# A change to a kernel

A Trainium2 kernel in Tile for eight cores. Each change is traced through the code before it is run; then its result is given, and at the end why.

## The inputs

From the reference program:

~~~python
D_MODEL = 1024
BATCH = 1
SEQ = 512
DEPTH = 2
N_META = 16
N_MIXERS = 2
EXPAND = 2
D_INNER = EXPAND * D_MODEL
RMS_EPS = 1e-6
N_RWKV_LAYERS = (DEPTH + 1) // 2
N_MLA_LAYERS = DEPTH // 2
RWKV_HEAD = 64
RWKV_HEADS = D_INNER // RWKV_HEAD
DECAY_LORA = 64
AAA_LORA = 64
RWKV_WIDTHS = (D_INNER, D_INNER, D_INNER, D_INNER, DECAY_LORA, AAA_LORA)
N_LERP = len(RWKV_WIDTHS)
RWKV_IN = sum(RWKV_WIDTHS)
GN_EPS = 64e-5
MLA_HEADS = 16
QK_NOPE = 128
QK_ROPE = 64
V_HEAD = 128
Q_LORA = 512
KV_LORA = 256
MLA_IN = Q_LORA + KV_LORA + QK_ROPE + D_INNER
ROPE_THETA = 10000.0
Q_BLOCK = 128
kernel_name = "hybrid_rwkv7_mla_meta_sandwich"
_drawn_inputs = setup_float32
def setup_float32(seed: int = 0) -> dict:
    key = jax.random.key(0)
    ks = jax.random.split(key, 24)
    f32 = jnp.float32
    nrm = lambda k, shape, s: jax.random.normal(k, shape, f32) * s
    NR, NM = N_RWKV_LAYERS, N_MLA_LAYERS
    return {
        "x": nrm(ks[0], (BATCH, SEQ, D_MODEL), 1.0),
        "meta_tokens": nrm(ks[1], (N_META, D_MODEL), 1.0),
        "norm_pre": 1.0 + nrm(ks[2], (DEPTH, D_MODEL), 0.02),
        "norm_post": 1.0 + nrm(ks[3], (DEPTH, D_MODEL), 0.02),
        "rwkv_mu": jax.random.uniform(ks[4], (NR, N_LERP, D_MODEL), f32),
        "rwkv_w_in": nrm(ks[5], (NR, D_MODEL, RWKV_IN), D_MODEL ** -0.5),
        "rwkv_w0": -2.0 + nrm(ks[6], (NR, D_INNER), 0.5),
        "rwkv_w2": nrm(ks[7], (NR, DECAY_LORA, D_INNER), 0.5 * DECAY_LORA ** -0.5),
        "rwkv_a0": nrm(ks[8], (NR, D_INNER), 0.1),
        "rwkv_a2": nrm(ks[9], (NR, AAA_LORA, D_INNER), 0.5 * AAA_LORA ** -0.5),
        "rwkv_k_k": 0.85 + nrm(ks[10], (NR, D_INNER), 0.05),
        "rwkv_k_a": 1.0 + nrm(ks[11], (NR, D_INNER), 0.05),
        "rwkv_r_k": nrm(ks[12], (NR, D_INNER), 0.1),
        "rwkv_ln_w": 1.0 + nrm(ks[13], (NR, D_INNER), 0.02),
        "rwkv_ln_b": nrm(ks[14], (NR, D_INNER), 0.02),
        "rwkv_w_out": nrm(ks[15], (NR, D_INNER, D_MODEL), D_INNER ** -0.5),
        "mla_w_in": nrm(ks[16], (NM, D_MODEL, MLA_IN), D_MODEL ** -0.5),
        "mla_q_norm": 1.0 + nrm(ks[17], (NM, Q_LORA), 0.02),
        "mla_w_q_up": nrm(ks[18], (NM, Q_LORA, MLA_HEADS * (QK_NOPE + QK_ROPE)), Q_LORA ** -0.5),
        "mla_kv_norm": 1.0 + nrm(ks[19], (NM, KV_LORA), 0.02),
        "mla_w_kv_up": nrm(ks[20], (NM, KV_LORA, MLA_HEADS * (QK_NOPE + V_HEAD)), KV_LORA ** -0.5),
        "mla_w_out": nrm(ks[21], (NM, D_INNER, D_MODEL), D_INNER ** -0.5),
    }
def setup_float32(seed=0):
    import zlib
    import numpy as np
    out = dict(_drawn_inputs(seed))
    spreads = {}
    factors = {'rwkv_k_k': 3.247,
     'rwkv_ln_w': 2.969,
     'mla_q_norm': 5.321,
     'mla_kv_norm': 3.479,
     'rwkv_ln_b': 3.634}
    for name, (base, spread) in spreads.items():
        noise = np.random.default_rng([zlib.crc32(name.encode()), seed]).standard_normal(out[name].shape)
        drawn = base * np.exp(spread * noise) if base else spread * noise
        out[name] = __import__('jax').numpy.asarray(drawn.astype(out[name].dtype))
    for name, factor in factors.items():
        out[name] = (out[name] * factor).astype(out[name].dtype)
    return out
def setup_inputs():
    return {k: jnp.asarray(v).astype(jnp.bfloat16) for k, v in setup_float32(0).items()}
~~~

## The kernel

This version passes the check below. Parts that the changes do not touch are left out, as marked.

~~~python
import math
import numpy as np
import ml_dtypes
import concourse.bass as bass
import concourse.tile as tile
from concourse import mybir
F = mybir.dt.float32
B = mybir.dt.bfloat16
U16 = mybir.dt.uint16
A = mybir.AluOpType
AF = mybir.ActivationFunctionType
AX = mybir.AxisListType
GROUPS = [list(range(8))]
S8 = ("core_a", "core_b", "hbm")
def input_shard_spec():
    return {
        "rwkv_w0": (None, S8),
        "rwkv_w2": (None, None, S8),
        "rwkv_a0": (None, S8),
        "rwkv_a2": (None, None, S8),
        "rwkv_k_k": (None, S8),
        "rwkv_k_a": (None, S8),
# ... lines 23 to 28 left out
def _consts():
# ... lines 30 to 32 left out
    def add(name, a):
        nonlocal off
        cols[name] = (off, a.shape[1])
        parts.append(a.astype(np.float32))
        off += a.shape[1]
    i = np.arange(128)
    add("ident", np.eye(128))
    add("m2", np.concatenate([(i[None, :] > i[:, None]), (i[None, :] >= i[:, None])], axis=1))
    j = np.arange(64)
    i64 = i % 64
    for b in (1, 2, 4, 8, 16, 32):
        m = (i64[:, None] // (2 * b) == j[None, :] // (2 * b)) & ((i64[:, None] // b) % 2 == 1) & ((j[None, :] // b) % 2 == 0)
        if b == 1:
            mt = (i64[:, None] // 2 == j[None, :] // 2) & (i64[:, None] % 2 == 0) & (j[None, :] % 2 == 1)
            add("mb1", np.concatenate([m, mt], axis=1))
        else:
            add(f"mb{b}", m)
    bd = (i[:, None] // 64 == i[None, :] // 64).astype(np.float32)
    add("bd", bd)
    add("cen", np.eye(128) - bd / 64.0)
    add("i64", np.eye(128)[:, :64] + np.eye(128)[:, 64:])
    ncol1 = off
    add("cmask", np.where(i[:, None] >= i[None, :], 0.0, -1e30))
# ... lines 56 to 60 left out
    add("cosq", sc_ * np.tile(np.cos(ang), (4, 1)))
    add("sinq", sc_ * np.tile(np.concatenate([np.sin(ang), -np.sin(ang)], axis=0), (2, 1)))
    big = np.concatenate(parts, axis=1).astype(ml_dtypes.bfloat16)
    pk = np.zeros((8, 128, 4, 66), np.float32)
    for r in range(8):
        p = np.concatenate([2 * r + np.arange(2), 16 + 64 * r + np.arange(64)]).astype(np.float32)
        an = inv[:, None] * p[None, :]
        pk[r, :, 2] = np.tile(np.cos(an), (4, 1))
        pk[r, :, 3] = np.tile(np.concatenate([-np.sin(an), np.sin(an)], axis=0), (2, 1))
        for c in range(66):
            t = int(p[c])
            cur = 71 + t if t < 16 else t - 16 - 63 * r
            pk[r, cur, 0, c] = 1.0
            pk[r, cur, 1, c] -= 1.0
            if t > 0:
                t -= 1
                pk[r, 71 + t if t < 16 else t - 16 - 63 * r, 1, c] += 1.0
    return cols, ncol1, big, pk.astype(ml_dtypes.bfloat16).reshape(8 * 128, 264)
def kernel(tc: tile.TileContext, ins: dict, outs: list) -> None:
    nc = tc.nc
    V, SC, PE, PO, SY = nc.vector, nc.scalar, nc.tensor, nc.gpsimd, nc.sync
# ... lines 82 to 88 left out
    NC_ = big.shape[1]
    cst = cp.tile([128, NC_], B, name="cst")
    def C(name, lo=0, hi=None):
        o, w = cols[name]
        return cst[:, o + lo:o + (w if hi is None else hi)]
    ident = C("ident")
    es_r = ExitStack()
    pp_ = es_r.enter_context(tc.sbuf_pool(name="pp", bufs=1, side="right"))
    xo = pp_.tile([128, 1024], B, name="xo")
    selr = cp.tile([128, 264], B, name="selr")
    SY.dma_start(out=xo[0:71, :], in_=ins["x"][0, bass.ds(pid * 63, 71), :])
    SC.dma_start(out=xo[71:87, :], in_=ins["meta_tokens"][:, :])
    SY.dma_start(out=selr[:], in_=pkdram[bass.ds(pid * 128, 128), :])
    prow = cp.tile([128, 128], B, name="prow")
    prob = cp.tile([128, 128], B, name="prob")
    V.memset(prow[:], 0.0)
    V.memset(prob[:], 0.0)
    SC.dma_start(out=prow[48:64, :], in_=ins["norm_pre"][:, :].rearrange("s (k p) -> (s k) p", p=128))
    SC.dma_start(out=prow[0:48, :], in_=ins["rwkv_mu"][0].rearrange("s (k p) -> (s k) p", p=128))
    SC.dma_start(out=cst[:, 0:ncol1], in_=cdram[:, 0:ncol1])
    win = ins["rwkv_w_in"][0].rearrange("(k p) n -> p k n", p=128)
    wl = pp_.tile([128, 8, 128], B, name="wl")
    wsec = {s: pp_.tile([128, 8, 256], B, name=f"wsec{s}") for s in (3, 1, 0, 2)}
    SY.dma_start(out=wl[:], in_=win[:, :, 8192:8320])
    wa2 = pp_.tile([128, 2, 256], B, name="wa2")
# ... lines 114 to 124 left out
    hT = cp.tile([128, 8, 66], B, name="hT")
    ones_b = cp.tile([128, 128], B, name="ones_b")
    epsc = cp.tile([128, 1], F, name="epsc")
    V.memset(epsc[:], 1e-6)
    dummy = cp.tile([128, 1], F, name="dummy")
    krz = cp.tile([128, 2, 528], B, name="krz")
    mwin = ins["mla_w_in"][0].rearrange("(k p) n -> p k n", p=128)
    wqu = ins["mla_w_q_up"][0].rearrange("(k p) (h c) -> p k h c", p=128, h=2)
    wq = cp.tile([128, 4, 2, 128], B, name="wq")
    wqr = cp.tile([128, 4, 2, 64], B, name="wqr")
    perm = cp.tile([128, 2, 2, 32], B, name="perm")
    wkv = cp.tile([128, 2, 2, 256], B, name="wkv")
    pc = cp.tile([128, 116], F, name="pc")
    yt = cp.tile([128, 8, 2, 66], B, name="yt")
    with ExitStack() as p1:
        sp = p1.enter_context(tc.sbuf_pool(name="sp", bufs=1))
        ps = p1.enter_context(tc.psum_pool(name="ps", bufs=1))
        def pt(tag, bufs, shape=(128, 512), dt=F):
            return ps.tile(list(shape), dt, tag=tag, bufs=bufs, name=tag)
        pp = pt("ch", 7, (128, 128), B)
        PE.transpose(pp[:, 0:128], prow[:], ident)
        V.tensor_copy(out=pc[:, 14:78], in_=pp[:, 0:64])
        def late_params():
            pp = pt("ch", 7, (128, 128), B)
            PE.transpose(pp[:, 0:128], prob[:], ident)
            V.tensor_copy(out=pc[:, 0:14], in_=pp[:, 0:14])
            V.tensor_copy(out=pc[:, 78:84], in_=pp[:, 16:22])
            V.tensor_scalar(out=pc[:, 100:116], in0=pp[:, 22:38], scalar1=0.5, scalar2=None, op0=A.mult)
            V.tensor_scalar(out=pc[:, 84:88], in0=pc[:, 0:4], scalar1=0.5, scalar2=None, op0=A.mult)
            V.tensor_scalar(out=pc[:, 88:90], in0=pc[:, 6:8], scalar1=0.5, scalar2=None, op0=A.mult)
            V.tensor_scalar(out=pc[:, 90:92], in0=pc[:, 6:8], scalar1=-0.5, scalar2=1.0, op0=A.mult, op1=A.add)
            V.tensor_scalar(out=pc[:, 92:94], in0=pc[:, 4:6], scalar1=-1.0, scalar2=None, op0=A.mult)
            for m in range(2):
                V.tensor_scalar(out=rkb[:, m, :], in0=C("bd"), scalar1=pc[:, 8 + m:9 + m], scalar2=None, op0=A.mult)
        rkb = cp.tile([128, 2, 128], B, name="rkb")
        def col(i):
            return pc[:, i:i + 1]
        t2 = [sp.tile([128, 2, 4, 64], B, name=f"t2_{i}") for i in range(5)]
        ttf = [sp.tile([128, 4, 128], B, name=f"ttf_{i}") for i in range(4)]
        mt = [sp.tile([128, 2, 64], B, name=f"mt_{i}") for i in range(3)]
        iz = sp.tile([128, 4, 64], B, name="iz")
        ones = ones_b
        V.memset(ones[:], 1.0)
        SC.activation(out=dummy[:], in_=epsc[:], func=AF.Abs_reciprocal_sqrt)
        NR = 87
        ss = sp.tile([128, 2], F, name="ss")
        rs = sp.tile([128, 2], F, name="rs")
        scr = pp_.tile([128, 1024], B, tag="tm", bufs=3, name="scr")
        V.scalar_tensor_tensor(out=scr[0:NR, 0:512], in0=xo[0:NR, 0:512], scalar=1.0, in1=xo[0:NR, 0:512], op0=A.mult, op1=A.mult, accum_out=ss[0:NR, 0:1])
        SC.activation(out=scr[0:NR, 512:1024], in_=xo[0:NR, 512:1024], func=AF.Square, accum_out=ss[0:NR, 1:2])
        V.tensor_scalar(out=rs[0:NR, 0:1], in0=ss[0:NR, 0:1], scalar1=1.0 / 1024, scalar2=1e-6, op0=A.mult, op1=A.add)
        SC.activation(out=rs[0:NR, 1:2], in_=ss[0:NR, 1:2], func=AF.Abs_reciprocal_sqrt, bias=rs[0:NR, 0:1], scale=1.0 / 1024)
        dh = pp_.tile([128, 132], B, name="dh")
        dl = pp_.tile([128, 132], B, name="dl")
        V.tensor_scalar(out=dh[0:NR, :], in0=selr[0:NR, 0:132], scalar1=rs[0:NR, 1:2], scalar2=None, op0=A.mult)
        V.scalar_tensor_tensor(out=dl[0:NR, :], in0=selr[0:NR, 0:132], scalar=rs[0:NR, 1:2], in1=dh[0:NR, :], op0=A.mult, op1=A.subtract)
        uo = pp_.tile([128, 544], F, tag="lnk", bufs=2, name="uo")[:, 0:528].rearrange("p (k t) -> p k t", t=66)
        dxo = pp_.tile([128, 544], F, tag="lnk", bufs=2, name="dxo")[:, 0:528].rearrange("p (k t) -> p k t", t=66)
        for j, (k0, k1) in enumerate(((0, 3), (3, 6), (6, 8))):
            nk = k1 - k0
            pu = pt("ch", 7, (128, 3, 132))
            for k in range(k0, k1):
                PE.matmul(pu[:, k - k0, :], xo[0:NR, k * 128:(k + 1) * 128], dh[0:NR, :], start=True, stop=False)
                PE.matmul(pu[:, k - k0, :], xo[0:NR, k * 128:(k + 1) * 128], dl[0:NR, :], start=False, stop=True)
            pre = pc[:, 62 + k0:62 + k1].unsqueeze(2).to_broadcast([128, nk, 66])
            V.tensor_tensor(out=dxo[:, k0:k1, :], in0=pu[:, 0:nk, 66:132], in1=pre, op=A.mult)
            for k in range(k0, k1):
                SC.activation(out=uo[:, k, :], in_=pu[:, k - k0, 0:66], func=AF.Copy, scale=col(62 + k))
        def warm(k):
            pw_ = pt("ch", 7)
            for _ in range(k):
                PE.matmul(pw_[:], ident, cst[:, 0:512], start=True, stop=True)
        warm(16)
        XM = pp_.tile([128, 4, 8, 66], B, name="XM")
        XL = pp_.tile([128, 2, 8, 66], B, name="XL")
        LOM = pp_.tile([128, 66], B, name="LOM")
        XS = [pp_.tile([128, 8, 8, 66], B, name=f"XS{s}") for s in range(4)]
        LO = pp_.tile([128, 8, 66], B, name="LO")
        def mub(s):
            return pc[:, 14 + s * 8:22 + s * 8].unsqueeze(2).to_broadcast([128, 8, 66])
        def olerp(dst, s, act):
            tm = pp_.tile([128, 8, 66], F, tag="tm", bufs=3, name="tm")
            if act:
                for k in range(8):
                    SC.activation(out=tm[:, k, :], in_=dxo[:, k, :], func=AF.Copy, scale=col(14 + s * 8 + k))
            else:
                V.tensor_tensor(out=tm[:], in0=dxo, in1=mub(s), op=A.mult)
            V.tensor_tensor(out=dst, in0=tm[:], in1=uo, op=A.add)
        olerp(XM[:, 1], 1, False)
        olerp(XL[:, 0], 4, True)
        olerp(XL[:, 1], 5, False)
        pl = pt("ch", 7)
        for k in range(8):
            PE.matmul(pl[0:64, 0:66], wl[:, k, 0:64], XL[:, 0, k, :], start=(k == 0), stop=(k == 7))
        for k in range(8):
            PE.matmul(pl[64:128, 0:66], wl[:, k, 64:128], XL[:, 1, k, :], start=(k == 0), stop=(k == 7))
        olerp(XM[:, 0], 0, True)
        SC.activation(out=LOM[0:64, :], in_=pl[0:64, 0:66], func=AF.Tanh)
        SC.copy(out=LOM[64:128, :], in_=pl[64:128, 0:66])
        olerp(XM[:, 2], 2, False)
        olerp(XM[:, 3], 3, True)
        with tc.collective(replica_groups=GROUPS, shared_outs=[t[:] for t in XS] + [LO[:]], sems=6) as cc0:
            cc = cc0
            def send(i, dst, src):
                return cc.remote_dma_broadcast_einops(dst, src, remote_sem=cc.sems[i], repeat="R p f -> S p R f", local_sem=cc.sems[5])
            def send_x(i, s):
                return send(i, XS[s][:].rearrange("p r k t -> p r (k t)"), XM[:, s].rearrange("p k t -> p (k t)"))
            incs = [send_x(0, 1), send(1, LO[:], LOM[:]), send_x(2, 0), send_x(3, 2), send_x(4, 3)]
            for i, t in enumerate((XS[1], LO, XS[0], XS[2], XS[3])):
                cc.wait_inc(cc.sems[i], incs[i], acquire=[t[:]])
        for i in range(5):
            PO.tensor_copy(out=t2[i][:].rearrange("p a h t -> p (a h) t"), in_=C("i64").unsqueeze(1).to_broadcast([128, 8, 64]))
        for i in range(4):
            PO.memset(ttf[i][:], 0.0)
        PO.tensor_copy(out=iz[:, 0:2, :], in_=C("i64").unsqueeze(1).to_broadcast([128, 2, 64]))
        PO.memset(iz[:, 2:4, :], 0.0)
        late_params()
        for s_ in (2, 3):
            PO.tensor_copy(out=wsec[s_][0:1, :, 0:1], in_=XS[0][0:1, 0, :, 0:1])
            SY.dma_start(out=wsec[s_][:], in_=win[:, :, bass.ds(pid * 256 + 2048 * s_, 256)])
        for j in range(2):
            ph = pt("ch", 7, (128, 4, 66))
            for k in range(4):
                PE.matmul(ph[:, k, :], xo[0:NR, (4 * j + k) * 128:(4 * j + k + 1) * 128], selr[0:NR, 0:66], start=True, stop=True)
            SC.copy(out=hT[:, 4 * j:4 * j + 4, :], in_=ph[:])
        geps = sp.tile([128, 1], F, name="geps")
        PO.memset(geps[:], 64e-5)
        HALF = [
            dict(T0=0, NT=272, reg=[(0, 16, 0, 8, 0, 2), (16, 272, 0, 4, 2, 66)], segs=[(0, 1, 16), (16, 2, 128)]),
            dict(T0=272, NT=256, reg=[(0, 256, 4, 8, 2, 66)], segs=[(0, 2, 128)]),
        ]
        state = {}
        K0 = math.exp(-0.5) * 0.5
        D = [None, None]
        def proj_gen(hf):
            H = HALF[hf]
            NT = H["NT"]
            def ht(tag, shape, dt=B, bufs=2):
                return (sp if tag[:2] in ("AR", "Bt", "Kt", "vb", "bo", "gh", "ys", "fe", "fm") else pp_).tile(shape, dt, tag=tag, bufs=bufs, name=f"{tag}{hf}")
            def pmm(p, pairs):
                for (a, b, r0, r1, c0, c1) in H["reg"]:
                    for i, (w, x) in enumerate(pairs):
                        PE.matmul(p[:, a:b], w, x[:, r0:r1, c0:c1], start=(i == 0), stop=(i == len(pairs) - 1))
            def proj(s, m):
                p = pt("ch", 7)
                pmm(p, [(wsec[s][:, k, m * 128:(m + 1) * 128], XS[s][:, :, k, :]) for k in range(8)])
                return p
            def sg(t, o, nch, n):
                return t[:, :, o:o + nch * n].rearrange("p m (c n) -> p m c n", n=n)
# ... lines 274 to 303 left out
            for si, (o, nch, n) in enumerate(segs):
# ... lines 305 to 310 left out
                for m in range(2):
                    V.tensor_tensor(out=Ep[si][:, m, :, 1:n + 2], in0=cc[:, m], in1=cc[:, m, :, mid:mid + 1].to_broadcast([128, nch, n + 1]), op=A.subtract)
                SC.activation(out=En[si][:], in_=Ep[si][:, :, :, 2:n + 2], func=AF.Exp, scale=K0)
                SC.activation(out=fm[si][:], in_=Ep[si][:, :, :, 1], func=AF.Exp, scale=K0)
# ... lines 315 to 322 left out
            for m in range(2):
                p = proj(0, m)
                SC.copy(out=rr[:, m, 0:NT], in_=p[:, 0:NT])
                yield
            for m in range(2):
                p = proj(2, m)
                SC.copy(out=vb[:, m, 0:NT], in_=p[:, 0:NT])
                yield
            tg = ht("thw", [128, 2, 272], F)
# ... lines 332 to 341 left out
            for m in range(2):
                V.tensor_scalar(out=km[:, m, 0:NT], in0=tha[:, m, 0:NT], scalar1=col(88 + m), scalar2=col(90 + m), op0=A.mult, op1=A.add)
            PO.tensor_tensor(out=kp[:, :, 0:NT], in0=kp[:, :, 0:NT], in1=km[:, :, 0:NT], op=A.mult)
            AR = [ht(f"AR_{n}", [128, 2, nch, 2, n], bufs=2) for si, (o, nch, n) in enumerate(segs)]
            Bt = [ht(f"Bt_{n}", [128, 2, nch, n], bufs=2) for si, (o, nch, n) in enumerate(segs)]
            Kt = [ht(f"Kt_{n}", [128, 2, nch, n], bufs=2) for si, (o, nch, n) in enumerate(segs)]
            for si, (o, nch, n) in enumerate(segs):
                V.scalar_tensor_tensor(out=Bt[si][:], in0=sg(bv_, o, nch, n), scalar=-0.5, in1=En[si][:], op0=A.mult, op1=A.mult)
                PO.tensor_tensor(out=AR[si][:, :, :, 0, :], in0=sg(kr, o, nch, n), in1=Ep[si][:, :, :, 1:n + 1], op=A.mult)
            yield
            for si, (o, nch, n) in enumerate(segs):
                V.tensor_tensor(out=AR[si][:, :, :, 1, :], in0=sg(rr, o, nch, n), in1=Ep[si][:, :, :, 2:n + 2], op=A.mult)
                PO.tensor_tensor(out=Kt[si][:], in0=sg(kp, o, nch, n), in1=En[si][:], op=A.mult)
            D[hf] = dict(AR=AR, Bt=Bt, Kt=Kt, vb=vb, bo=bo, gh=gh, fe=fe, fm=fm, g=False, v=False)
            yield
            D[hf]["v"] = True
            PO.tensor_tensor(out=rk[:, :, 0:NT], in0=rr[:, :, 0:NT], in1=kp[:, :, 0:NT], op=A.mult)
            for m in range(2):
                p2 = pt("ch", 7)
# ... lines 361 to 366 left out
        def side_gen():
            PO.memset(krz[:], 0.0)
            SY.dma_start(out=cst[:, ncol1:], in_=cdram[:, ncol1:])
            for h in range(2):
                SY.dma_start(out=wq[:, :, h, :], in_=wqu[:, :, h, 0:128])
                SY.dma_start(out=wqr[:, :, h, :], in_=wqu[:, :, h, 128:192])
            SY.dma_start(out=wkv[:], in_=ins["mla_w_kv_up"][0].rearrange("(k p) (h c) -> p k h c", p=128, h=2))
            step_f()
            for d in range(2):
                PO.tensor_copy(out=perm[:, :, d, :], in_=C("ident").rearrange("p (a d j) -> p a d j", a=2, d=2)[:, :, 1 - d, :])
            yield
        CH = [(0, 0, 0, 16, 0), (0, 1, 0, 128, 16), (0, 1, 1, 128, 144), (1, 0, 0, 128, 0), (1, 0, 1, 128, 128)]
        K = {}
        def chunk_gen(ci):
# ... lines 381 to 384 left out
            bw = min(n, 64)
            blk = [slice(i * bw, (i + 1) * bw) for i in range(n // bw)]
            def ct(tag, shape, dt=B, bufs=4):
                return sp.tile(shape, dt, tag=f"{tag}_{n}", bufs=1 if first else bufs, name=tag)
            s1 = ct("s1", [128, 2, 2, 2, n])
            s2 = ct("s2", [128, 2, 2, 2, n])
            s1f = s1[:].rearrange("p q m a t -> p (q m) a t")
            s2f = s2[:].rearrange("p q m a t -> p (q m) a t")
            TT = t2[ci]
            mk = C("m2").rearrange("p (a t) -> p a t", a=2)[0:n, :, 0:n].unsqueeze(1).to_broadcast([n, 2, 2, n])
            mb1 = C("mb1").bitcast(U16).rearrange("p (a t) -> p a t", a=2)[0:n, :, 0:bw].unsqueeze(2).to_broadcast([n, 2, 2, bw])
            for q in range(2):
                r0, r1 = 64 * q, 64 * q + 64
# ... lines 398 to 405 left out
                V.copy_predicated(TT[0:n, :, 2 * q:2 * q + 2, 0:bw], mb1, p3[0:n, :, :, 0:bw])
                SC.copy(out=s1[0:n, q, :, :, 0:n], in_=p1[0:n, :, :, 0:n])
                PO.tensor_tensor(out=s1[0:n, q, :, 1, 0:n], in0=s1[0:n, q, :, 1, 0:n], in1=C("m2", 128, 256)[0:n, 0:n].unsqueeze(1).to_broadcast([n, 2, n]), op=A.mult)
                yield
            bkt = ct("bkt", [128, 2, 256])
            vtok = ct("vtok", [128, 256])
            rhs = ct("rhs", [128, 4, 2, 64])
            def tok_copies():
                ptr = pt("ch", 7, (128, 8, 128), B)
                for m in range(2):
                    PE.transpose(ptr[0:n, 0 + m, :], AR[:, m, c, 0, :], ident)
                    PE.transpose(ptr[0:n, 2 + m, :], Bt[:, m, c, :], ident)
                    PE.transpose(ptr[0:n, 4 + m, :], Kt[:, m, c, :], ident)
                SC.copy(out=rhs[0:n, :, 0, :], in_=ptr[0:n, 0:2, :].rearrange("p m (q j) -> p (m q) j", q=2))
                SC.copy(out=bkt[0:n, :, :], in_=ptr[0:n, 2:6, :].rearrange("p (a m) j -> p a (m j)", a=2))
                pv = pt("ch", 7)
                for m in range(2):
                    PE.matmul(pv[0:n, m * 128:(m + 1) * 128], vb[:, m, to:to + n], C("cen"), start=True, stop=True)
                SC.copy(out=vtok[0:n, :], in_=pv[0:n, 0:256])
            def akv():
                pa = pt("ch", 7, (128, 4, 64))
                for q in range(2):
                    for m in range(2):
                        PE.matmul(pa[0:n, 2 * m + q, :], s2f[0:n, 2 * q + m, 0, 0:n], vtok[0:n, (2 * m + q) * 64:(2 * m + q + 1) * 64], start=True, stop=True)
                SC.copy(out=rhs[0:n, :, 1, :], in_=pa[0:n, :, :])
            def kscores():
                for q in range(2):
                    r0, r1 = 64 * q, 64 * q + 64
                    p2 = pt("ch", 7, (128, 2, 2, 128))
                    for m in range(2):
                        PE.matmul(p2[0:n, m, :, 0:n], Kt[r0:r1, m, c, :], AR[r0:r1, m, c, :, :], start=True, stop=True)
                    SC.copy(out=s2[0:n, q, :, :, 0:n], in_=p2[0:n, :, :, 0:n])
                    PO.tensor_tensor(out=s2[0:n, q, :, :, 0:n], in0=s2[0:n, q, :, :, 0:n], in1=mk, op=A.mult)
            side = [kscores, tok_copies, akv]
            lv = [b for b in (2, 4, 8, 16, 32) if 2 * b <= n]
            for b in lv:
                px = pt("ch", 7, (128, 4, 64))
                for h in range(4):
                    for k_ in blk:
                        PE.matmul(px[k_, h, 0:bw], s1f[k_, h, 0, k_], TT[k_, 0, h, 0:bw], start=True, stop=True)
                X = ct("X", [128, 4, 64], bufs=4)
                V.tensor_tensor(out=X[0:n, :, 0:bw], in0=px[0:n, :, 0:bw], in1=C(f"mb{b}")[0:n, 0:bw].unsqueeze(1).to_broadcast([n, 4, bw]), op=A.mult)
                yield
                pq = pt("ch", 7, (128, 2, 4, 64))
                if b == 32:
                    PE.matmul(pq[64:128, 1], ident[64:128, 64:128], TT[64:128, 1], start=True, stop=True)
                for h in range(4):
                    for k_ in blk:
                        if b < 32 or k_ is blk[0]:
                            PE.matmul(pq[k_, 0, h, 0:bw], TT[k_, 1, h, 0:bw], X[k_, h, 0:bw], start=True, stop=True)
                        acc = b == 32 and k_ is not blk[0]
                        PE.matmul(pq[k_, 1, h, 0:bw], X[k_, h, 0:bw], TT[k_, 1, h, 0:bw], start=not acc, stop=True, skip_group_check=acc)
                if b < 32:
                    V.tensor_tensor(out=TT[0:n, :, :, 0:bw], in0=pq[0:n, :, :, 0:bw], in1=TT[0:n, :, :, 0:bw], op=A.add)
                else:
                    V.tensor_tensor(out=TT[0:64, 0], in0=pq[0:64, 0], in1=TT[0:64, 0], op=A.add)
                    V.tensor_tensor(out=ttf[ci - 1][0:64, :, 0:64], in0=pq[0:64, 1], in1=TT[0:64, 1], op=A.add)
                    SC.copy(out=ttf[ci - 1][64:128, :, 64:128], in_=pq[64:128, 1])
                if side and d["v"]:
                    side.pop(0)()
                yield
            if first:
                TF = TT[:, 1]
            else:
                TF = ttf[ci - 1]
                px = pt("ch", 7, (128, 4, 64))
                for h in range(4):
                    PE.matmul(px[64:128, h, :], s1f[0:64, h, 0, 64:128], TT[0:64, 0, h, :], start=True, stop=True)
                x6 = ct("x6", [128, 4, 64], bufs=3)
                SC.copy(out=x6[64:128], in_=px[64:128])
                yield
                pq = pt("ch", 7, (128, 4, 64))
# ... lines 478 to 483 left out
            while side:
                side.pop(0)()
            K[ci] = dict(s1f=s1f, s2f=s2f, vtok=vtok, bkt=bkt, TF=TF, rhs=rhs, ct=ct)
            if first:
                step_wu(ci)
                yield
                while not d["g"]:
                    yield
                step_ps(ci)
                step_py(ci)
                step_n1(ci)
                yield
                step_n2(ci, V)
                yield
        def step_wu(ci):
            k_, n = K[ci], CH[ci][3]
            pw = pt("ch", 7, (128, 4, 2, 64))
            for q in range(2):
                for m in range(2):
                    PE.matmul(pw[0:n, 2 * m + q, :, :], k_["TF"][0:n, 2 * q + m, 0:n], k_["rhs"][0:n, 2 * m + q, :, :], start=True, stop=True)
            WU = k_["ct"]("WU", [128, 4, 2, 64])
            if ci % 2:
                SC.copy(out=WU[0:n], in_=pw[0:n])
            else:
                V.tensor_copy(out=WU[0:n], in_=pw[0:n])
            k_["WU"] = WU
        def step_ps(ci):
            k_, n = K[ci], CH[ci][3]
            WU, bkt, vtok = k_["WU"], k_["bkt"], k_["vtok"]
            if ci:
                pb = pt("ch", 7, (128, 2, 2, 64))
                pS = pb[:, 1]
            else:
                pS = ps.tile([128, 2, 64], F, tag="cs", bufs=1, name="cs")[:]
            if ci:
                PE.matmul(pb[:], ident, iz[:], start=True, stop=True)
                for q in range(2):
                    for m in range(2):
                        h = 2 * m + q
                        PE.matmul(pb[64 * q:64 * q + 64, 0, m, :], WU[0:n, h, 0, :], bkt[0:n, 0, h * 64:h * 64 + 64], start=False, stop=True, skip_group_check=True)
            for m in range(2):
                for q in range(2):
                    h = 2 * m + q
                    PE.matmul(pS[64 * q:64 * q + 64, m, :], bkt[0:n, 0, h * 64:h * 64 + 64], WU[0:n, h, 1, :], start=(ci == 0), stop=(ci > 0), skip_group_check=(ci > 0))
                    PE.matmul(pS[64 * q:64 * q + 64, m, :], bkt[0:n, 1, h * 64:h * 64 + 64], vtok[0:n, h * 64:h * 64 + 64], start=False, stop=True, skip_group_check=(ci > 0))
            if ci:
                V.tensor_copy(out=mt[ci - 1][:], in_=pb[:, 0])
            k_["pS"] = pS
        def step_f():
            fs = sp.tile([128, 4, 2], F, name="fs")
            for ci in range(1, 5):
                hf, si, c = CH[ci][0:3]
                hp, sp_, c_ = CH[ci - 1][0:3]
                V.tensor_tensor(out=fs[:, ci - 1, :], in0=D[hp]["fe"][sp_][:, :, c_], in1=D[hf]["fm"][si][:, :, c], op=A.mult)
            state["f"] = fs
        def step_sn(ci):
            Sn = sp.tile([128, 2, 64], B, tag="S", bufs=2, name="Sn")
            V.tensor_tensor(out=Sn[:], in0=K[ci - 1]["pS"], in1=state["f"][:, ci - 1, :].unsqueeze(2).to_broadcast([128, 2, 64]), op=A.mult)
            K[ci]["S"] = Sn
            if ci < 4:
                for m in range(2):
                    for q in range(2):
                        e = slice(64 * q, 64 * q + 64)
                        PE.matmul(K[ci]["pS"][e, m, :], mt[ci - 1][e, m, :], Sn[e, m, :], start=False, stop=True, skip_group_check=True)
        def step_g(ci):
            hf, si, c, n, to = CH[ci]
            k_ = K[ci]
            pg = pt("ch", 7, (128, 2, 128))
            PE.matmul(pg[:], ident, D[hf]["AR"][si][:, :, c, 1, :], start=True, stop=True)
            for q in range(2):
                for m in range(2):
                    h = 2 * m + q
                    PE.matmul(pg[64 * q:64 * q + 64, m, :], k_["WU"][0:n, h, 0, :], k_["s1f"][0:n, 2 * q + m, 1, 0:n], start=False, stop=True, skip_group_check=True)
            k_["G"] = k_["ct"]("G", [128, 2, 128])
            SC.copy(out=k_["G"][:], in_=pg[:])
        def step_py(ci):
            hf, si, c, n, to = CH[ci]
            k_ = K[ci]
            if ci == 1:
                py = ps.tile([128, 2, 128], F, tag="cs", bufs=1, name="cs")
            else:
                py = pt("ch", 7, (128, 2, 128))
            for m in range(2):
                for q in range(2):
                    h = 2 * m + q
                    PE.matmul(py[64 * q:64 * q + 64, m, 0:n], k_["WU"][0:n, h, 1, :], k_["s1f"][0:n, 2 * q + m, 1, 0:n], start=True, stop=False)
                    PE.matmul(py[64 * q:64 * q + 64, m, 0:n], k_["vtok"][0:n, h * 64:h * 64 + 64], k_["s2f"][0:n, 2 * q + m, 1, 0:n], start=False, stop=True)
                    if ci:
                        e = slice(64 * q, 64 * q + 64)
                        PE.matmul(py[e, m, 0:n], k_["S"][e, m, :], k_["G"][e, m, :], start=False, stop=True, skip_group_check=True)
            k_["py"] = py
        def step_n1(ci):
            hf, si, c, n, to = CH[ci]
            k_ = K[ci]
            py = k_["py"]
            sq2 = sp.tile([128, 2, 128], B, tag="sq2", bufs=2, name="sq2")
            SC.activation(out=sq2[:, :, 0:n], in_=py[:, :, 0:n], func=AF.Square)
            yn = sp.tile([128, 2, 128], F, tag="yn", bufs=2, name="yn")
            V.tensor_tensor(out=yn[:, :, 0:n], in0=py[:, :, 0:n], in1=D[hf]["gh"][:, :, to:to + n], op=A.mult)
            k_.update(sq2=sq2, yn=yn)
        def step_n2(ci, E_):
            hf, si, c, n, to = CH[ci]
            k_ = K[ci]
            yn = k_["yn"]
            p2 = pt("ch", 7, (128, 2, 128))
            PE.matmul(p2[:, :, 0:n], C("bd"), k_["sq2"][:, :, 0:n], start=True, stop=True)
            rv = sp.tile([128, 2, 128], F, tag="rv", bufs=2, name="rv")
            SC.activation(out=rv[:, :, 0:n], in_=p2[:, :, 0:n], func=AF.Abs_reciprocal_sqrt, bias=geps[:], scale=1.0 / 64)
            V.tensor_tensor(out=yn[:, :, 0:n], in0=yn[:, :, 0:n], in1=rv[:, :, 0:n], op=A.mult)
            dst = yt[:, :, :, 0:2] if ci == 0 else yt[:, 2 * ci - 2:2 * ci, :, 2:66]
            tt = 2 if ci == 0 else 64
            E_.tensor_tensor(out=dst.rearrange("p s m t -> p m s t"), in0=yn[:, :, 0:n].rearrange("p m (s t) -> p m s t", t=tt), in1=D[hf]["bo"][:, :, to:to + n].rearrange("p m (s t) -> p m s t", t=tt), op=A.add)
        def post_gen():
            for ci in range(1, 5):
                step_wu(ci)
            for ci in range(1, 4):
                step_ps(ci)
            for ci in range(1, 5):
                step_g(ci)
                step_sn(ci)
            step_py(1)
            step_n1(1)
            step_py(2)
            step_n1(2)
            step_n2(1, PO)
            step_py(3)
            step_n1(3)
            step_n2(2, PO)
            step_py(4)
            step_n1(4)
            step_n2(3, PO)
            step_n2(4, V)
            yield
        done = set()
        def task(name, gen, ready):
            return dict(name=name, gen=gen, ready=ready, live=None)
        def load_gen():
            nonlocal wc, wg, wp, wout
            es_r.close()
            wp = es.enter_context(tc.sbuf_pool(name="wp", bufs=1, side="right", reuse_waits="tile"))
            wc = wp.tile([128, 8, 1024], B, name="wc")
            for i in range(2):
                SY.dma_start(out=wc[:, 4 * i:4 * i + 4, 0:832], in_=mwin[:, 4 * i:4 * i + 4, 0:832])
            wout = wp.tile([128, 16, 1024], B, tag="wo", name="wout")
            for i in range(4):
                SY.dma_start(out=wout[:, 4 * i:4 * i + 4, :], in_=ins["rwkv_w_out"][0].rearrange("(k p) n -> p k n", p=128)[:, 4 * i:4 * i + 4, :])
            wg = wp.tile([128, 8, 2048], B, tag="wg", name="wg")
            for i in range(4):
                SY.dma_start(out=wg[:, 2 * i:2 * i + 2, :], in_=mwin[:, 2 * i:2 * i + 2, 832:2880])
            PO.tensor_copy(out=wc[:, :, 832:896], in_=wc[:, :, 768:832])
            for d in range(2):
                PO.tensor_copy(out=wc[:, :, 896 + 64 * d:928 + 64 * d], in_=wc[:, :, 800:832])
                PO.tensor_copy(out=wc[:, :, 928 + 64 * d:960 + 64 * d], in_=wc[:, :, 768:800])
            yield
        wc = wg = wp = wout = None
# ... lines 639 to 650 left out
        STEPS = {}
# ... lines 652 to 668 left out
    yr = cp.tile([128, 8, 2, 66], B, name="yr")
    with tc.collective(replica_groups=GROUPS, shared_outs=[yr[:]], sems=1) as cc:
        (recv,) = cc.sems
        inc = cc.remote_dma_broadcast_einops(yr[:].rearrange("p r m t -> p r (m t)"), yt[:].rearrange("p s m t -> p s (m t)"), remote_sem=recv, rearrange="R P S F -> S P R F")
        cc.wait_inc(recv, inc, acquire=[yr[:]])
    with ExitStack() as p2:
        sp = p2.enter_context(tc.sbuf_pool(name="sp2", bufs=1, reuse_waits="tile"))
        ps = p2.enter_context(tc.psum_pool(name="ps2", bufs=1, reuse_waits="tile"))
        def pt(tag, bufs, shape=(128, 512), dt=F):
            return ps.tile(list(shape), dt, tag=tag, bufs=bufs, name=tag)
        def st(name, shape, dt=B, bufs=1, tag=None):
            return sp.tile(shape, dt, name=name, tag=tag or name, bufs=bufs)
        def cb(i, n, t):
            return pc[:, i:i + n].unsqueeze(2).to_broadcast([128, n, t])
        def rb(r, n):
            return r.unsqueeze(1).to_broadcast([128, n, r.shape[-1]])
        def ars(dst, src, scale):
            SC.activation(out=dst, in_=src, func=AF.Abs_reciprocal_sqrt, bias=epsc[:], scale=scale)
        idF = st("idF", [128, 128], F)
        PO.tensor_copy(out=idF[:], in_=ident)
        pm = [pt("pg", 2, (128, 4, 66)) for _ in range(2)]
        for n in range(8):
# ... lines 691 to 696 left out
        for j in range(2):
            js = slice(4 * j, 4 * j + 4)
            SC.activation(out=sq[:, js, :], in_=pm[j][:], func=AF.Square)
            V.tensor_tensor(out=mn[:, js, :], in0=pm[j][:], in1=cb(100 + 4 * j, 4, 66), op=A.mult)
# ... lines 701 to 704 left out
        GR = ((V, slice(0, 3)), (PO, slice(6, 8)), (V, slice(3, 6)))
# ... lines 706 to 728 left out
        aK = sp.tile([128, 8, 3, 66], B, name="aK")
        aQ = sp.tile([128, 8, 4, 64], B, name="aQ")
        ET = mybir.EngineType
        with tc.manual_schedule(engines={ET.PE, ET.Activation, ET.DVE}):
            pkv = pt("pg", 2, (128, 4, 66))
            pq = [pt("pg", 2, (128, 2, 66)), pt("pS", 3, (128, 2, 66))]
            prc = [pt("po0", 1, (128, 66)), pt("po1", 1, (128, 66))]
            def c_up(dst, n):
                for i_, k in enumerate((0, 1, 2, 6, 7, 3, 4, 5)):
                    PE.matmul(dst, wc[:, k, n * 128:(n + 1) * 128], u2[:, k, :], start=(i_ == 0), stop=(i_ == 7))
# ... lines 739 to 743 left out
            for n in range(4):
                c_up(pkv[:, n, :], 4 + n)
            SC.copy(out=h1t[:], in_=ph[:])
            SC.activation(out=csq[:, 4:6, :], in_=pkv[:, 0:2, :], func=AF.Square)
            V.tensor_tensor(out=cg[:, 4:6, :], in0=pkv[:, 0:2, :], in1=cb(82, 2, 66), op=A.mult)
# ... lines 749 to 765 left out
            SC.activation(out=dummy[:], in_=epsc[:], func=AF.Exp)
        with tc.collective(replica_groups=GROUPS, shared_outs=[aK[:], aQ[:]], sems=2) as cc:
            for i_, (dst_, src_) in enumerate(((aK, cK), (aQ, cQ))):
                inc = cc.remote_dma_broadcast_einops(dst_[:].rearrange("p r k t -> p r (k t)"), src_[:].rearrange("p k t -> p (k t)"), remote_sem=cc.sems[i_], repeat="R p f -> S p R f")
                cc.wait_inc(cc.sems[i_], inc, acquire=[dst_[:]])
        wo2 = wp.tile([128, 16, 1024], B, tag="wo", name="wo2")
        PO.tensor_copy(out=wo2[0:1, :, 0:1], in_=aQ[0:1, 0, 0, 0:16].unsqueeze(2))
        wo2v = wo2[:].rearrange("p (r m) n -> p m r n", m=2)
        wod = ins["mla_w_out"][0].rearrange("(r m p) n -> p m r n", m=2, p=128)
        np2 = sp.tile([128, 512], B, name="np2")
# ... lines 776 to 778 left out
        for j in range(2):
            SY.dma_start(out=np2[64 * j:64 * j + 64, :], in_=ins["norm_post"][1:2, 512 * j:512 * j + 512].to_broadcast([64, 512]))
        prF = st("prF", [128, 128], F)
        for j in range(2):
            V.tensor_copy(out=prF[:, 64 * j:64 * j + 64], in_=C("i64"))
        Pb = [st(f"P{i}", [128, 640]) for i in range(4)]
        for t_ in Pb:
            PO.memset(t_[:, 528:640], 0.0)
        gT = st("gT", [128, 2, 8, 64], F)
        gth = st("gth", [128, 2, 8, 64], F)
        pgs = {}
        def gate(m, rs):
            if m not in pgs:
                pgs[m] = pt("pG", 1, (128, 8, 64))
            for r_ in rs:
                j = 2 * r_ + m
                for k in range(8):
                    PE.matmul(pgs[m][:, r_, :], wg[:, k, j * 128:(j + 1) * 128], u2[:, k, 2:66], start=(k == 0), stop=(k == 7))
        def gate_act(m):
            SC.activation(out=gth[:, m], in_=pgs[m][:], func=AF.Tanh, scale=0.5)
            V.scalar_tensor_tensor(out=gT[:, m], in0=gth[:, m], scalar=1.0, in1=pgs[m][:], op0=A.add, op1=A.mult)
# ... lines 800 to 805 left out
        for k in range(2):
            PO.tensor_copy(out=ckv[:, k, 0:512].rearrange("p (r t) -> p r t", t=64), in_=aK[:, :, k, 2:66])
            PO.tensor_copy(out=ckv[:, k, 512:528].rearrange("p (r t) -> p r t", t=2), in_=aK[:, :, k, 0:2])
        oh = [st(f"ot{h}", [128, 8, 64]) for h in range(2)]
        orv = [sp.tile([128, 8, 64], B, name=f"orv{h}") for h in range(2)]
        og = [st(f"og{h}", [128, 8, 64]) for h in range(2)]
        todo = [(3, 0), (2, 0), (1, 0), (0, 0), (3, 1), (2, 1), (1, 1), (0, 1)]
        Q = [dict() for _ in todo]
        acc = []
        def k_up(h):
            p = pt("pg", 2)
            p2_ = pt("po0", 1)
            for k in range(2):
                PE.matmul(p[:], wkv[:, k, h, 0:128], aK[:, :, k, 2:66], start=(k == 0), stop=(k == 1))
            for k in range(2):
                PE.matmul(p2_[:, 0:16], wkv[:, k, h, 0:128], aK[:, :, k, 0:2], start=(k == 0), stop=(k == 1))
            SC.copy(out=kT[:, h, 0:512], in_=p[:])
            V.tensor_copy(out=kT[:, h, 512:528], in_=p2_[:, 0:16])
        def q_up(h):
            p = pt("pS", 3) if h == 0 else pt("po0", 1)
            for k in range(4):
                PE.matmul(p[:], wq[:, k, h, :], aQ[:, :, k, :], start=(k == 0), stop=(k == 3))
            SC.activation(out=qn[:, h, :], in_=p[:], func=AF.Copy, scale=scale)
        def vals(j0, nj):
            n = 16 if j0 == 4 else 128
            p = pt("po0", 1, (128, 2, 256)) if j0 == 4 else pt("pg", 2, (128, 2, 256))
            for j in range(nj):
                for k in range(2):
                    PE.matmul(p[0:n, j, :], ckv[:, k, (j0 + j) * 128:(j0 + j) * 128 + n], wkv[:, k, :, 128:256], start=(k == 0), stop=(k == 1))
            SC.copy(out=vx[0:n, j0:j0 + nj, :], in_=p[0:n, 0:nj, :])
# ... lines 836 to 848 left out
        def R_(x):
            q = Q[x]
            q["mx"] = mx = st("mx", [128, 5], F, bufs=4)
            if todo[x][0] == 3:
                V.tensor_reduce(out=mx[:, 0:1], in_=q["pS"][:, 0:512], op=A.max, axis=AX.X, negate=True)
                V.tensor_reduce(out=mx[:, 3:4], in_=q["pz"][:], op=A.max, axis=AX.X, negate=True)
                V.tensor_tensor(out=mx[:, 0:1], in0=mx[:, 0:1], in1=mx[:, 3:4], op=A.min)
            else:
                V.tensor_reduce(out=mx[:, 0:1], in_=q["pS"][:, 0:q["nk"] + 16], op=A.max, axis=AX.X, negate=True)
        def E_(x):
            q = Q[x]
            P, mx, lo = Pb[x % 4], q["mx"], q["lo"]
            if todo[x][0] == 3:
                SC.activation(out=P[:, 0:512], in_=q["pS"][:, 0:512], func=AF.Exp, bias=mx[:, 0:1], accum_out=mx[:, 1:2])
                SC.activation(out=P[:, 512:528], in_=q["pz"][:], func=AF.Exp, bias=mx[:, 0:1], accum_out=mx[:, 4:5])
            else:
                SC.activation(out=P[:, lo:528], in_=q["pS"][:, 0:q["nk"] + 16], func=AF.Exp, bias=mx[:, 0:1], accum_out=mx[:, 1:2])
        def N_(x):
            q = Q[x]
            mx = q["mx"]
            if todo[x][0] == 3:
                V.tensor_tensor(out=mx[:, 1:2], in0=mx[:, 1:2], in1=mx[:, 4:5], op=A.add)
            V.reciprocal(out=mx[:, 2:3], in_=mx[:, 1:2])
            q["dg"] = dg = st("dg", [128, 128], bufs=3)
            V.tensor_scalar(out=dg[:], in0=ident, scalar1=mx[:, 2:3], scalar2=None, op0=A.mult)
        def T_(x):
            i, h = todo[x]
            q = Q[x]
            P, lo, dg = Pb[x % 4], q["lo"], q["dg"]
            q["pP"] = pP = pt("pg", 2, (128, 4, 128))
            q["PT"] = st("PT", [128, 5, 128], bufs=3)
            if i == 3:
                q["pM"] = pt("po1", 1, (128, 128))
                PE.matmul(q["pM"][0:16, :], P[:, 512:528], dg[:], start=True, stop=True)
            for j in range(min(i + 2, 4)):
                PE.matmul(pP[:, j, :], P[:, lo + j * 128:lo + (j + 1) * 128], dg[:], start=True, stop=True)
        def C_(x):
            i, h = todo[x]
            q = Q[x]
            nb = min(i + 2, 4)
            if i == 3:
                V.tensor_copy(out=q["PT"][0:16, 4, :], in_=q["pM"][0:16, :])
            SC.copy(out=q["PT"][:, 0:nb, :], in_=q["pP"][:, 0:nb, :])
        def O_(x):
            i, h = todo[x]
            q = Q[x]
            q["pO"] = pO = pt("po0", 1, (128, 128)) if x < 5 else pt("pS", 3, (128, 128))
            for j in range(i + 1):
                PE.matmul(pO[:], vx[:, j, h * 128:(h + 1) * 128], q["PT"][:, j, :], start=(j == 0), stop=False)
            PE.matmul(pO[:], vx[0:16, 4, h * 128:(h + 1) * 128], q["PT"][0:16, i + 1, :], start=False, stop=True)
        def D_(x):
            i, h = todo[x]
            V.tensor_copy(out=oh[h][:, 2 * i:2 * i + 2, :], in_=Q[x]["pO"][:].rearrange("p (s t) -> p s t", t=64))
            if x == 7:
                gated(0)
            if i == 0:
                with tc.collective(replica_groups=GROUPS, shared_outs=[orv[h][:]], sems=1) as cc:
                    (recv,) = cc.sems
                    inc = cc.remote_dma_broadcast_einops(orv[h][:], oh[h][:], remote_sem=recv, rearrange="R P S F -> S P R F")
                    cc.wait_inc(recv, inc, acquire=[orv[h][:]])
        def warm(n):
            p = pt("pg", 2)
            for _ in range(n):
                PE.matmul(p[:], ident, cst[:, 0:512], start=True, stop=True)
        def gated(h):
            V.tensor_tensor(out=og[h][:], in0=orv[h][:], in1=gT[:, h], op=A.mult)
        def part(h, rs):
            if not acc:
                acc.append(pt("po1", 1))
            for r_ in rs:
                for j in range(2):
                    PE.matmul(acc[0][64 * j:64 * j + 64, 0:512], og[h][:, r_, :], wo2[:, 2 * r_ + h, 512 * j:512 * j + 512], start=(h == 0 and r_ == 0), stop=(h == 1 and r_ == 7))
        with tc.manual_schedule(engines={ET.PE, ET.Activation, ET.DVE}):
# ... lines 922 to 984 left out
            NP = 2
            W = 512 // NP
# ... lines 987 to 989 left out
            fa = [wp.tile([128, 8, W], B, name=f"fa{i}") for i in range(NP)]
# ... lines 991 to 1000 left out
~~~

## The check

Each version is built for the chip and then run in the instruction-level simulator with its race detector on. The run must end, and the outputs must be finite and agree with the reference within bounds. A version can fail by a data race, a semaphore race, a deadlock, NaN or inf, wrong values, a read of memory that it has not written, or a refusal by the build. The simulator fills memory that was never written with NaN and refuses most reads of bytes that still belong to an earlier tile. Tile gives a tile its slot at its first write; tiles of one tag take their slots in the order in which the code first writes them, while other ready work may be reordered; a deadlock over slots is found when the kernel is built. The race detector takes semaphore waits and drains, with what follows from them, as order. Queue order serves between TensorE's matmuls and transposes, except in the row-tile case below; on another engine it does not order a compute instruction's write after an earlier compute instruction's read, whatever the distance. It also counts as data races, when nothing orders them, two engines on one PSUM bank and 32-partition quadrant, reads included; two matmuls from different row tiles of one tiling mode into one bank and quadrant; and two Pool instructions in which different Q7 cores both read or both write the same 16 partitions, the cores being counted from each operand's start partition. A wait on an engine's compute instruction covers its earlier compute instructions. Most reads of SBUF or PSUM bytes last written under another tensor's name are refused, padding included.

## Change 1, to the kernel above

~~~diff
--- before.py
+++ after.py
@@ -527,7 +527,7 @@
                     PE.matmul(pS[64 * q:64 * q + 64, m, :], bkt[0:n, 0, h * 64:h * 64 + 64], WU[0:n, h, 1, :], start=(ci == 0), stop=(ci > 0), skip_group_check=(ci > 0))
                     PE.matmul(pS[64 * q:64 * q + 64, m, :], bkt[0:n, 1, h * 64:h * 64 + 64], vtok[0:n, h * 64:h * 64 + 64], start=False, stop=True, skip_group_check=(ci > 0))
             if ci:
-                V.tensor_copy(out=mt[ci - 1][:], in_=pb[:, 0])
+                (SC.copy if ci == 1 else V.tensor_copy)(out=mt[ci - 1][:], in_=pb[:, 0])
             k_["pS"] = pS
         def step_f():
             fs = sp.tile([128, 4, 2], F, name="fs")
@@ -564,12 +564,13 @@
             else:
                 py = pt("ch", 7, (128, 2, 128))
             for m in range(2):
-                for q in range(2):
-                    h = 2 * m + q
-                    PE.matmul(py[64 * q:64 * q + 64, m, 0:n], k_["WU"][0:n, h, 1, :], k_["s1f"][0:n, 2 * q + m, 1, 0:n], start=True, stop=False)
-                    PE.matmul(py[64 * q:64 * q + 64, m, 0:n], k_["vtok"][0:n, h * 64:h * 64 + 64], k_["s2f"][0:n, 2 * q + m, 1, 0:n], start=False, stop=True)
+                hq = [(q, 2 * m + q, slice(64 * q, 64 * q + 64)) for q in range(2)]
+                for q, h, e in hq:
+                    PE.matmul(py[e, m, 0:n], k_["WU"][0:n, h, 1, :], k_["s1f"][0:n, 2 * q + m, 1, 0:n], start=True, stop=False)
+                for q, h, e in hq:
+                    PE.matmul(py[e, m, 0:n], k_["vtok"][0:n, h * 64:h * 64 + 64], k_["s2f"][0:n, 2 * q + m, 1, 0:n], start=False, stop=True)
+                for q, h, e in hq:
                     if ci:
-                        e = slice(64 * q, 64 * q + 64)
                         PE.matmul(py[e, m, 0:n], k_["S"][e, m, :], k_["G"][e, m, :], start=False, stop=True, skip_group_check=True)
             k_["py"] = py
         def step_n1(ci):
@@ -594,25 +595,32 @@
             tt = 2 if ci == 0 else 64
             E_.tensor_tensor(out=dst.rearrange("p s m t -> p m s t"), in0=yn[:, :, 0:n].rearrange("p m (s t) -> p m s t", t=tt), in1=D[hf]["bo"][:, :, to:to + n].rearrange("p m (s t) -> p m s t", t=tt), op=A.add)
         def post_gen():
-            for ci in range(1, 5):
-                step_wu(ci)
-            for ci in range(1, 4):
-                step_ps(ci)
-            for ci in range(1, 5):
-                step_g(ci)
-                step_sn(ci)
-            step_py(1)
-            step_n1(1)
-            step_py(2)
-            step_n1(2)
-            step_n2(1, PO)
-            step_py(3)
-            step_n1(3)
-            step_n2(2, PO)
-            step_py(4)
-            step_n1(4)
-            step_n2(3, PO)
-            step_n2(4, V)
+            ET_ = mybir.EngineType
+            with tc.manual_schedule(engines={ET_.PE, ET_.Activation, ET_.DVE}):
+                for ci in range(1, 5):
+                    step_wu(ci)
+                for ci in range(1, 4):
+                    step_ps(ci)
+                step_sn(1)
+                step_g(1)
+                step_sn(2)
+                step_g(2)
+                step_sn(3)
+                step_g(3)
+                step_sn(4)
+                step_py(1)
+                step_g(4)
+                step_n1(1)
+                step_py(2)
+                step_n1(2)
+                step_n2(1, PO)
+                step_py(3)
+                step_n1(3)
+                step_n2(2, PO)
+                step_py(4)
+                step_n1(4)
+                step_n2(3, V)
+                step_n2(4, V)
             yield
         done = set()
         def task(name, gen, ready):
~~~

### Trace

1. The hunks in order.
 - `step_ps`: the evacuation `mt[ci - 1][:]` from `pb[:, 0]` moves to ScalarE for `ci == 1` and stays on VectorE for 2 and 3. It touches one "ch" bank and the SBUF tile `mt[0]`.
 - `step_py`: for each `m`, the two WU matmuls come first, then the two vtok matmuls, then the two `k_["S"]` matmuls. It touches one bank of `py` ("cs" for ci 1, "ch" otherwise).
 - `post_gen`: the whole body goes under `tc.manual_schedule` for PE, Activation and DVE. `step_sn(ci)` now precedes `step_g(ci)`, `step_py(1)` sits between `step_sn(4)` and `step_g(4)`, and `step_n2(3, PO)` becomes `step_n2(3, V)`. It touches the tags "ch" (7), "cs" (1), "S" (2), "G" (4), "WU" (4), "sq2", "yn" and "rv" (2 each).

2. `step_ps`, ci = 1. `pb` is (128, 2, 2, 64) fp32, 1024 bytes per partition, so one bank. `SC.copy(out=mt[0][:], in_=pb[:, 0])` reads PSUM and writes bf16 SBUF, which is legal for ScalarE. Can it meet a PE write in that bank? The next PE writes into the bank are in `step_sn(1)`, into `K[1]["pS"]`, which is `pb[:, 1]`. These matmuls also read `mt[0]`, so they wait on that very copy. The earlier PE writes into the bank are tracked for the copy by bank. `step_sn(2)` reads `pS` on VectorE later, behind those matmuls. The hunk closes on the `mt[ci - 1][e, m, :]` operand.

3. `step_py` bits. `py` is (128, 2, 128) fp32, 1 KiB, one bank. For m = 0 the q = 0 matmul with `start=True` covers partitions 0-63 and clears quadrants 0 and 1; q = 1 covers 64-127 and clears quadrants 2 and 3. Does the second start wipe the first group? The Trainium skill's PSUM page puts the zero region at the bank times the quadrants written, so the two are disjoint. The vtok and S matmuls then add. For m = 1 the start clears the bits of m = 0 in the same quadrants, but all three matmuls of m = 0 are already issued, and nothing more is added to columns 0-127. The sums stay right.

4. `step_py` row tiles. The WU and vtok matmuls contract over `0:n`, 128 rows for ci 1 to 4. The S matmul contracts over `e`, 64 rows: q = 0 uses rows 0-63 into partitions 0-63, q = 1 uses rows 64-127 into partitions 64-127. The two row tiles write different quadrants. The S matmul of q = 1 is followed by m = 1, WU, a full-row matmul, in another tiling mode, as happened before. No pair of 64-row tiles shares a quadrant, so this closes.

5. `post_gen` operands. `step_sn(1)` reads `K[0]["pS"]` and `state["f"]`. `step_f()` is called in `side_gen`; the task ordering lines are left out, and nothing in the hunk moves them. `step_g(ci)` needs `WU` and `s1f` only, so its place after `step_sn(ci)` moves no read before a write. `step_py(1)` needs G of ci 1, produced by `step_g(1)`, which is earlier.

6. Tag "S" under the fixed order. The tile is `sp.tile([128, 2, 64], B, tag="S", bufs=2, name="Sn")`. First writes, all on VectorE:
 - `step_sn(1)`: Sn1 in slot 0.
 - `step_sn(2)`: Sn2 in slot 1.
 - `step_sn(3)`: Sn3 needs a slot, so Sn1 must be released.
 - `step_sn(4)`: Sn4 needs Sn2 released.
 A release depends on all accessors. Who reads Sn1? The matmuls in `step_sn(1)`, with `Sn[e, m, :]`, and, through `K[ci]["S"] = Sn`, the matmul `PE.matmul(py[e, m, 0:n], k_["S"][e, m, :], k_["G"][e, m, :], ...)` in `step_py(1)`.

7. Where is `step_py(1)` on the PE queue? The new code order is sn1, g1, sn2, g2, sn3, g3, sn4, py1. Question: can py1 run before the Sn3 write? On PE, the sn3 matmuls stand before py1. They read Sn3. Sn3 is written by VectorE only after slot 0 is free. Slot 0 is free only after the py1 matmuls that read Sn1. With PE kept in written order the chain is: Sn3 write waits for py1; py1 stands behind the sn3 matmuls; the sn3 matmuls wait for the Sn3 write. That is a cycle.

8. Does the older version have the same cycle? Its code also had all four `step_sn` before `step_py(1)`, with two slots. But PE was not held there: other ready work may be reordered. While the Sn3 write waited for a slot, py1 was ready as soon as Sn1 and G1 existed, since "cs" is free once `step_sn(1)` has read `K[0]["pS"]`. The scheduler could lift py1 and release Sn1; py2 likewise released Sn2 for Sn4. `tc.manual_schedule(engines={ET_.PE, ET_.Activation, ET_.DVE})` takes that freedom away on PE, which is the queue where it was needed.

9. Could Sn4 be fine if Sn3 were? Sn2 is read by `step_py(2)`, which stands after sn4 and py1 on PE. `step_sn(4)` issues no matmuls (`if ci < 4`), yet py1 does not need Sn4. The Sn4 write on VectorE waits for py2. Before py2, PE has py1, then g4; neither needs VectorE work after Sn4. py2 itself takes a "ch" tile and does not need `step_n1(1)`. So this second wait closes through PE alone, provided a "ch" bank is free, and sn3 remains the certain cycle.

10. Other tags, briefly. "yn" and "sq2" with two slots: the n1(3) tiles need n2(1), which is written before n1(3). "rv": n2(3) needs n2(1) finished, also earlier. "G" and "WU" have four slots for four chunks. For "ch", pS of ci 1 to 3 hold three banks, and the G banks are released by `SC.copy`. `step_n2(3, V)` writes `yt` from SBUF tiles, legal for VectorE. None of these adds a fault.

11. One reservation: the builder's exact handling of `manual_schedule` is not printed. If it kept only the listed engines in written order, as the name and its use around the attention part suggest, the cycle of step 7 is in every schedule and is found when slots are assigned. Wrong sums, races and illegal operands were not found, so the forecast is a build that stops on the slot of "S" at the third `step_sn`.

Verdict before the run: it deadlocks (chance of passing: 5 in 100).

### Result

The version deadlocked.

~~~text
concourse.bass_interp.DeadlockException: Deadlock detected!
Tile Sn_1927 (needed by I-1928, InstTensorTensor from kernel.py::541) is waiting for a slot of tag 'S' of pool 'sp' (bufs=2); all of that tag's slots are held by Sn_1899, Sn_1913.
If the tiles on a line above must be live at the same time, raise bufs= for their tag or give some of them another tag.
Core 0, ins I-1929, InstMatmult from kernel.py::547 deadlocked waiting for instruction I-1928, InstTensorTensor from kernel.py::541 to complete in instruction I-1929
Core 0, ins I-1930, InstMatmult from kernel.py::547 deadlocked waiting for instruction I-1928, InstTensorTensor from kernel.py::541 to complete in instruction I-1930
Core 0, ins I-1930, InstMatmult from kernel.py::547 deadlocked waiting for instruction I-1929, InstMatmult from kernel.py::547 to start in instruction I-1930
Core 0, ins I-1931, InstMatmult from kernel.py::547 deadlocked waiting for instruction I-1929, InstMatmult from kernel.py::547 to start in instruction I-1931
Core 0, ins I-1932, InstMatmult from kernel.py::547 deadlocked waiting for instruction I-1931, I
~~~

## Trying a fix

Step 7 found it: Sn_1927 is the third `Sn`, kernel.py::541 its write I-1928, line 547 its matmuls, and Sn_1899 and Sn_1913 the two slots of 'S'. The message is cut at its end. Four slots cure step 9's wait too and keep the new order.

~~~diff
--- before.py
+++ after.py
@@ -538,5 +538,5 @@
             state["f"] = fs
         def step_sn(ci):
-            Sn = sp.tile([128, 2, 64], B, tag="S", bufs=2, name="Sn")
+            Sn = sp.tile([128, 2, 64], B, tag="S", bufs=4, name="Sn")
             V.tensor_tensor(out=Sn[:], in0=K[ci - 1]["pS"], in1=state["f"][:, ci - 1, :].unsqueeze(2).to_broadcast([128, 2, 64]), op=A.mult)
             K[ci]["S"] = Sn
~~~

Exactly four `Sn` tiles are ever written, so with four slots no write waits for `step_py`, and the written order on PE closes no cycle. Two more slots cost 2 x 256 = 512 bytes per partition in `sp`; whether they fit rests on left-out lines, but a refusal is unlikely. "cs", "yn" and "rv" release in written order, so a hidden second deadlock is unlikely too. Chance of passing: 87 in 100.

The patched version was refused by the build.

~~~text
ValueError: Not enough space for pool "sp" with 75.75 kb per partition, max_allocated=0 in MemoryType.SB. There was 75.5625 kb per partition left
Pool allocated at kernel.py:140
~~~

### A second try, on top of the first

The first try's cause is not refuted: the build stopped at pool "sp", before the slots were tested. Its patch fell short on space. With four slots "sp" asks 75.75 kb and 75.5625 kb is left, 192 bytes too few. One `Sn` slot is 2 x 64 bf16, 256 bytes, so three slots make 75.5 kb and leave 64 bytes. Sn3 then takes the third slot, which breaks the cycle of step 7. Sn4 takes the slot of Sn1, released by `step_py(1)`, and must not be asked for ahead of that reader. So `step_sn(4)` goes behind `step_py(1)`: it issues no matmul and `step_py(1)` nothing on VectorE, so the order within each engine stays as the change wrote it.

~~~diff
--- before.py
+++ after.py
@@ -538,5 +538,5 @@
             state["f"] = fs
         def step_sn(ci):
-            Sn = sp.tile([128, 2, 64], B, tag="S", bufs=4, name="Sn")
+            Sn = sp.tile([128, 2, 64], B, tag="S", bufs=3, name="Sn")
             V.tensor_tensor(out=Sn[:], in0=K[ci - 1]["pS"], in1=state["f"][:, ci - 1, :].unsqueeze(2).to_broadcast([128, 2, 64]), op=A.mult)
             K[ci]["S"] = Sn
@@ -608,6 +608,6 @@
                 step_sn(3)
                 step_g(3)
+                step_py(1)
                 step_sn(4)
-                step_py(1)
                 step_g(4)
                 step_n1(1)
~~~

The pool fits by 64 bytes. Sn1, Sn2 and Sn3 get slots at once; `step_py(1)` needs only Sn1, G of chunk 1 and "cs", which `step_sn(1)` frees, so it releases the slot for Sn4. No later write of "S" exists. The remaining risk is a fault past the scheduling that neither run has reached, such as a race around the moved copy or `step_n2(3, V)`; the trace found none. Chance of passing: 88 in 100.

The patched version passed the check.

The run confirms that three slots fit pool "sp" and that the build orders all four `Sn` writes; it passed the check but was not run on a chip. The patch cures the fault; against the four slots of the first try it gives up only that Sn4 can be written before `step_py(1)` reads Sn1. Three slots without the swap were not run, and in the printed code `step_py(1)` needs nothing that waits for Sn4, so "must not be asked for" is unproven. The list after "needs only" is too short: `step_py(1)` also reads `WU`, `s1f`, `vtok` and `s2f`, which are all written earlier.

## Why change 1 failed

The deciding rule, that a tile takes a slot at its first write and a deadlock over slots is found at the build, comes from the check's description. PE, held in the written order, cannot issue `step_py(1)`, the reader that would free the slot, ahead of the `step_sn(3)` matmuls that wait for the third `Sn`. The earlier kernel had the same `bufs=2` and the same order of `step_sn` and `step_py(1)`, but outside `manual_schedule`, where ready work could be issued ahead of waiting work.

On a chip. The build stops while the instructions are being ordered, so no program exists and nothing reaches a chip.

The trace in hindsight. Steps 6 and 7 decided it, and the first message confirms them.

Step 5 is false in one place: `step_g` does not need `WU` and `s1f` only, since its first matmul also reads `D[hf]["AR"]`; the hunk does not move the writes of that tile, so no fault follows.

Step 8 explained the passing kernel by the scheduler's freedom, which fits its pass. Step 11's doubt about what `manual_schedule` keeps is settled for PE by the first result. Step 9's view of the fourth Sn was never run as written: the first build stops at the third, and the patched version has a third slot and `step_sn(4)` behind `step_py(1)`. Step 5 rested on left-out task lines.

To carry over. When a block is put under `tc.manual_schedule`, count for each tag the tiles first written before the last reader of the oldest one in the written order. Where they are more than `bufs` and the younger tiles that hold the tag's other slots are all live until that reader, a write waits for that reader, and it is a deadlock if the reader stands, on a held engine, behind work that waits for that write. An order that passed while work could be reordered may then fail. Before raising `bufs`, count the bytes that the pool has left.
